# A change to a kernel

A Trainium2 kernel in Tile for eight cores. Each change is traced through the code before it is run; then its result is given, and at the end why.

## The inputs

From the reference program:

~~~python
D_MODEL = 1024
BATCH = 1
SEQ = 1024
DEPTH = 1
N_BRANCH = 4
MIX = D_MODEL // 4
ML_HEADS = 4
ML_DH = MIX // ML_HEADS
ML_CHUNK = 64
GLA_HEADS = 4
GLA_DH = MIX // GLA_HEADS
GLA_RANK = 16
GLA_TAU = 16.0
GLA_CHUNK = 16
CONF_WIDTH = 31
SC_WIDTH = 3
FFN_WIDTH = 3
FFN_HIDDEN = ((8 * D_MODEL // 3 + 255) // 256) * 256
EPS = 1e-6
IN_SPLITS = (
    ("ml_q", MIX), ("ml_k", MIX), ("ml_v", MIX), ("ml_o", MIX),
    ("ml_i", ML_HEADS), ("ml_f", ML_HEADS),
    ("gla_q", MIX), ("gla_k", MIX), ("gla_v", MIX), ("gla_r", MIX), ("gla_a", GLA_RANK),
    ("conf", 2 * MIX),
    ("sc", 3 * MIX),
    ("gate", N_BRANCH * D_MODEL),
)
IN_WIDTH = sum(w for _, w in IN_SPLITS)
kernel_name = "hybrid_gated_mlstm_gla_conformer_shortconv_block"
_drawn_inputs = setup_float32
def setup_float32(seed: int = 0) -> dict:
    key = jax.random.key(0)
    keys = list(jax.random.split(key, 40))
    def nrm(shape, scale):
        return jax.random.normal(keys.pop(), shape, jnp.float32) * scale
    L = DEPTH
    D = D_MODEL
    return {
        "x": nrm((BATCH, SEQ, D), 1.0),
        "c": nrm((BATCH, D), 1.0),
        "ada_w": nrm((L, D, 6 * D), 0.5 * D ** -0.5),
        "ada_b": nrm((L, 6 * D), 0.02),
        "tm_pre_g": 1.0 + nrm((L, D), 0.05),
        "tm_post_g": 1.0 + nrm((L, D), 0.05),
        "cm_pre_g": 1.0 + nrm((L, D), 0.05),
        "cm_post_g": 1.0 + nrm((L, D), 0.05),
        "w_in": nrm((L, D, IN_WIDTH), D ** -0.5),
        "ml_i_bias": nrm((L, ML_HEADS), 0.1),
        "ml_f_bias": 3.0 + nrm((L, ML_HEADS), 0.5),
        "ml_norm_g": 1.0 + nrm((L, MIX), 0.05),
        "w_ml_out": nrm((L, MIX, D), MIX ** -0.5),
        "gla_w_a2": nrm((L, GLA_RANK, MIX), GLA_RANK ** -0.5),
        "gla_a_bias": nrm((L, MIX), 0.1),
        "gla_norm_g": 1.0 + nrm((L, MIX), 0.05),
        "w_gla_out": nrm((L, MIX, D), MIX ** -0.5),
        "conf_dw_w": nrm((L, CONF_WIDTH, MIX), CONF_WIDTH ** -0.5),
        "conf_dw_b": nrm((L, MIX), 0.02),
        "conf_ln_g": 1.0 + nrm((L, MIX), 0.05),
        "conf_ln_b": nrm((L, MIX), 0.02),
        "w_conf_out": nrm((L, MIX, D), MIX ** -0.5),
        "conf_out_b": nrm((L, D), 0.02),
        "sc_dw_w": nrm((L, SC_WIDTH, MIX), SC_WIDTH ** -0.5),
        "w_sc_out": nrm((L, MIX, D), MIX ** -0.5),
        "merge_gate_b": nrm((L, N_BRANCH * D), 0.02),
        "w_o": nrm((L, D, D), D ** -0.5),
        "ffn_w_up": nrm((L, D, 2 * FFN_HIDDEN), D ** -0.5),
        "ffn_dw_w": nrm((L, FFN_WIDTH, 2 * FFN_HIDDEN), FFN_WIDTH ** -0.5),
        "ffn_w_down": nrm((L, FFN_HIDDEN, D), FFN_HIDDEN ** -0.5),
    }
def setup_float32(seed=0):
    import zlib
    import numpy as np
    out = dict(_drawn_inputs(seed))
    spreads = {}
    factors = {'tm_post_g': 3.828,
     'cm_pre_g': 2.903,
     'cm_post_g': 3.894,
     'ml_i_bias': 64.0,
     'ml_norm_g': 8.0,
     'gla_a_bias': 8.0,
     'gla_norm_g': 8.0,
     'conf_dw_b': 8.0,
     'conf_ln_g': 8.0,
     'conf_ln_b': 40.845,
     'conf_out_b': 29.215,
     'merge_gate_b': 8.0}
    for name, (base, spread) in spreads.items():
        noise = np.random.default_rng([zlib.crc32(name.encode()), seed]).standard_normal(out[name].shape)
        drawn = base * np.exp(spread * noise) if base else spread * noise
        out[name] = __import__('jax').numpy.asarray(drawn.astype(out[name].dtype))
    for name, factor in factors.items():
        out[name] = (out[name] * factor).astype(out[name].dtype)
    return out
def setup_inputs():
    return {k: jnp.asarray(v).astype(jnp.bfloat16) for k, v in setup_float32(0).items()}
~~~

## The kernel

This version passes the check below. Parts that the changes do not touch are left out, as marked.

~~~python
import numpy as np
import ml_dtypes
import concourse.bass as bass
import concourse.tile as tile
from concourse import mybir
from concourse import replica_groups as rgm
from concourse.libnrt import PhysicalAddress
BF = mybir.dt.bfloat16
F = mybir.dt.float32
I16 = mybir.dt.int16
A = mybir.ActivationFunctionType
O = mybir.AluOpType
X = mybir.AxisListType.X
ds = bass.ds
G8 = [list(range(8))]
EPS = 1e-6
NEG = -1e30
HW = 384
def input_shard_spec():
    return {
        "x": (None, ("core_a", "core_b", "hbm"), None),
        "c": (None, ("core_a", "core_b", "hbm")),
        "ada_w": (None, ("core_a", "core_b", "hbm"), None),
    }
# ... lines 25 to 45 left out
def kernel(tc, ins, outs):
    nc = tc.nc
    V, S, P, T = nc.vector, nc.scalar, nc.gpsimd, nc.tensor
# ... lines 49 to 54 left out
    with tc.sbuf_pool(name="sb", bufs=1) as sb, tc.psum_pool(name="ps", bufs=1) as ps:
        def psum(shape, dt, tag, bufs, name):
            return ps.tile(shape, dt, tag=tag, bufs=bufs, name=name)
        def mm(shape, name, dt=F):
            return psum(shape, dt, "mm", 4, name)
        def sm(shape, name, dt=F):
            return psum(shape, dt, "sm", 4, name)
        def t_(shape, dt, name, **k):
            return sb.tile(shape, dt, name=name, **k)
        live = []
        cap_now = [3.3]
        def ld(out, in_, cost=0.0, q=None, cap=None):
            cap = cap or cap_now[0]
            d = (q or nc.sync).dma_start(out=out, in_=in_)
            if cost:
                tot = 0.0
                for prev, c_ in reversed(live):
                    tot += c_
                    if tot >= cap:
                        tc.add_manual_dep(d.ins, prev.ins.name,
# ... lines 75 to 79 left out
        def v128(name):
            return ins[name][0, :].rearrange("(r c) -> r c", c=128)
# ... lines 82 to 115 left out
        def load_w1(j, cap=None):
            for k in (0, 4):
                ld(w1[j][:, k:k + 4], w_in[:, k:k + 4, ds(offs[j], 128)], 0.75, cap=cap)
        def load_wg(b):
            for k in (0, 4):
                ld(wg[b][:, k:k + 4], w_in[:, k:k + 4, ds(pid * 128 + 3352 + 1024 * b, 128)], 0.75)
        def row(r0, n, src, q=None):
            ld(R3[r0:r0 + n, :], src, q=q)
# ... lines 124 to 158 left out
        def a2a(dst, src, pat="R p S f -> S p R f"):
            with tc.collective(replica_groups=G8, shared_outs=[dst], sems=1) as cc:
                inc = cc.remote_dma_broadcast_einops(dst, src, remote_sem=cc.sems[0], rearrange=pat)
                cc.wait_inc(cc.sems[0], inc, acquire=[dst])
        def ag(dst, src):
            with tc.collective(replica_groups=G8, shared_outs=[dst], sems=1) as cc:
                inc = cc.remote_dma_broadcast_einops(dst, src, remote_sem=cc.sems[0], repeat="R p f -> S p R f")
                cc.wait_inc(cc.sems[0], inc, acquire=[dst])
        ET = mybir.EngineType
        with tc.manual_schedule(engines={ET.PE, ET.Activation, ET.DVE, ET.Pool}):
# ... lines 169 to 192 left out
            def mod_mm(w, n, name):
                pm = sm([128, 32], "pm" + name)
                for i in range(n):
                    T.matmul(pm[:, i:i + 1], w[:, 128 * i:128 * i + 128], cs[:], start=True, stop=True)
                mine = t_([128, n], F, "mm" + name)
                V.tensor_copy(mine[:], pm[:, 0:n])
                ev = t_([128, 8, n], F, "me" + name)
                res = t_([128, n], F, "mr" + name)
                def fin(bias):
                    V.tensor_reduce(out=res[:], in_=ev[:].rearrange("p r i -> p i r"), axis=X, op=O.add)
                    V.tensor_tensor(out=res[:], in0=res[:], in1=bias, op=O.add)
                return res, ev, mine, fin
            px = [mm([128, 4, 128], "px", BF) for _ in range(2)]
            def px_tr(i):
                for k in range(4):
                    T.transpose(px[i][:, k, :], xs[:, 512 * i + 128 * k:512 * i + 128 * k + 128], ident)
# ... lines 209 to 212 left out
            def to_cols(R, n, name):
                v = t_([128, n], F, name)
                pv = sm([128, n], "pv", BF)
                T.transpose(pv[:], R[0:n, :], ident[0:n, 0:n])
                V.tensor_copy(v[:], pv[:])
                return v
# ... lines 219 to 279 left out
            def diag(eng, i0):
                eng.tensor_tensor(out=dg[:, i0:i0 + 4, :], in0=ident.unsqueeze(1).to_broadcast([128, 4, 128]),
                                  in1=cw[:, i0:i0 + 4].unsqueeze(2).to_broadcast([128, 4, 128]), op=O.mult)
            for i0 in range(0, 28, 4):
                diag(P, i0)
            def modulate(k):
                o = hT[:, k // 2, :, k % 2, :]
                V.tensor_scalar(out=o, in0=o, scalar1=G1[:, k:k + 1], scalar2=SH1[:, k:k + 1], op0=O.mult, op1=O.add)
# ... lines 288 to 313 left out
            NS = (8, 8, 6)
            def load_dn(j, tags, after=None):
                n = 8 // len(tags)
                w = [t_([128, n, 1024], BF, f"w_dn{j}{i}", tag=tag) for i, tag in enumerate(tags)]
                for s4 in range(NS[j]):
                    r0 = 256 * s4 + 128 * j if j < 2 else 2048 + 128 * s4
                    d_ = ld(w[s4 // n][:, s4 % n], dn_d[r0:r0 + 128, :], 0.8)
                    if after is not None:
                        tc.add_manual_dep(d_.ins, after.ins.name,
                                          mybir.DependencyInfo(mybir.DependencyClass.Sync, mybir.DependencyReason.DATA), reason="behind the exchange")
                w_dn[j] = (lambda M, s4, cols: w[s4 // n][0:M, s4 % n, cols])
            def proj(w, h, name, k0=0, k1=8, p_=None):
                p_ = p_ or mm([128, 512], name)
                for kt in range(k0, k1):
                    T.matmul(toks(p_), w[:, kt, :], hT[:, kt // 2, 4 * h:4 * h + 4, kt % 2, :], start=kt == 0, stop=kt == 7)
                return p_
            def toks(p_):
                return p_[:].rearrange("p (s t) -> p s t", s=4)
# ... lines 332 to 334 left out
            def gate(b, h, k0=0, k1=8, p_=None):
                p_ = p_ or mm([128, 8, 64], "p2")
                for kt in range(k0, k1):
                    T.matmul(p_[:], wg[b][:, kt, :], hT[:, kt // 2, :, kt % 2, tsl[h]], start=kt == 0, stop=kt == 7)
                return p_
            def gate_fin(b, h, p2):
                S.activation(gs[b][:, h], p2[:], A.Tanh, scale=0.5, bias=hv[:, b:b + 1])
            def gblock(bh, extra=None):
                dst = [gr[b][:, h] for b, h in bh] + ([extra[0][:]] if extra else [])
                with tc.collective(replica_groups=G8, shared_outs=dst, sems=len(dst)) as cc:
                    incs = [cc.remote_dma_broadcast_einops(dst[i], gs[b][:, h], remote_sem=cc.sems[i], rearrange="R p S f -> S p R f") for i, (b, h) in enumerate(bh)]
                    if extra:
                        incs.append(cc.remote_dma_broadcast_einops(dst[-1], extra[1][:], remote_sem=cc.sems[len(bh)], repeat="R p f -> S p R f"))
                    for i in range(len(dst)):
                        cc.wait_inc(cc.sems[i], incs[i], acquire=[dst[i]])
            def a2a_many(pairs):
                with tc.collective(replica_groups=G8, shared_outs=[d[:] for d, _, _ in pairs], sems=len(pairs)) as cc:
                    incs = []
                    for i, (d, s_, kind) in enumerate(pairs):
                        kw = {"rearrange": "R p S f -> S p R f"} if kind else {"repeat": "R p f -> S p R f"}
                        incs.append(cc.remote_dma_broadcast_einops(d[:], s_[:], remote_sem=cc.sems[i], **kw))
                    for i, (d, _, _) in enumerate(pairs):
                        cc.wait_inc(cc.sems[i], incs[i], acquire=[d[:]])
# ... lines 358 to 369 left out
            def ab_step(k0, k1, js=(0, 1)):
                for kt in range(k0, k1):
                    if 0 in js and kt in (2, 3):
                        modulate(kt)
                    for i in [2 * j + h for j in js for h in range(2)]:
                        proj(w1[i // 2], i % 2, "p1", kt, kt + 1, pAB[i])
# ... lines 376 to 385 left out
            sxx = t_([128, 128], F, "sxx")
            S.activation(sxx[:], pxx[:], A.Copy)
            V.tensor_tensor(out=lf, in0=mn, in1=ll, op=O.subtract)
            V.tensor_tensor_scan(bl, ones4[:, 0:128], lf, 0.0, O.mult, O.add)
# ... lines 390 to 395 left out
            V.tensor_copy(sA[:, 0:4, :], toks(pAB[0]))
            S.activation(sA[:, 4:8, :], toks(pAB[1]), A.Copy)
            v1 = t_([128, 48], F, "v1")
            pv1 = sm([128, 32], "pv1", BF)
# ... lines 400 to 406 left out
            for i in range(2):
                T.matmul(pla[:, i, :], wa2[:, 128 * i:128 * i + 128], a_sb[:], start=True, stop=True)
            ab_step(4, 8, (1,))
            la = t_([128, 5, 2, 128], F, "la")
            for i in range(2):
                S.activation(la[:, 0, i, :], pla[:, i, :], A.Abs, bias=v1[:, 36 + i:37 + i])
            S.activation(la[:, 2], la[:, 0], A.Exp, scale=-1.0)
            S.activation(la[:, 3], la[:, 2], A.Ln, bias=1.0)
            for i in range(2):
                V.tensor_scalar(out=la[:, 1, i, :], in0=pla[:, i, :], scalar1=v1[:, 36 + i:37 + i], scalar2=0.0, op0=O.add, op1=O.min)
            V.tensor_tensor(out=ml_, in0=bl, in1=cm, op=O.add)
            V.tensor_copy(sB[:, 0:4, :], toks(pAB[2]))
            S.activation(sB[:, 4:8, :], toks(pAB[3]), A.Copy)
            a2a_many([(rA, sA, 1), (rB, sB, 1)])
            sc4 = t_([4, 16], F, "sc4")
# ... lines 422 to 428 left out
            pE = sm([128, 4, 128], "pE")
            T.matmul(pE[:], ident, negm.unsqueeze(1).to_broadcast([128, 4, 128]), start=True, stop=False)
            for h in range(4):
                T.matmul(pE[:, h, :], ndexp[:, 128 * h:128 * h + 128], cm, start=False, stop=h == 3)
            p20 = proj(w1[2], 0, "p1")
            pS = sm([128, 24], "pS")
            T.matmul(pS[:, 12:16], zz, d4, start=True, stop=True)
            T.matmul(pS[:, 0:12], ones4[:, 0:128], sc4[:, 0:12], start=True, stop=True)
            bg4 = bg[:].rearrange("p a (i s) -> p a i s", i=4)
            D3 = t_([128, 2, 320], F, "D3", tag="hx")
# ... lines 439 to 442 left out
            def decay(i):
                n = 32 * (i + 1)
                V.tensor_tensor(out=D3[:, :, o3[i]:o3[i] + n], in0=bg[:, :, n - 1:n].to_broadcast([128, 2, n]), in1=bg[:, :, 0:n], op=O.subtract)
            decay(3)
            S.activation(EkB[:, :, 192:320], D3[:, :, 192:320], A.Exp, scale=1.0 / 16)
            V.tensor_copy(zc[:], pS[:, 12:16])
            V.tensor_copy(pay[:, 129:137], pS[:, 0:8])
# ... lines 450 to 452 left out
            PW = t_([128, 4, 128], BF, "PW")
            for h in range(4):
                S.activation(PW[:, h, :], pE[:, h, :], A.Exp, bias=zc[:, h:h + 1])
            S.activation(sC[:, 0:4, 32:160], toks(p20), A.Copy)
            S.activation(sC[:, 1:5, 0:32], toks(p20)[:, :, 96:128], A.Copy)
            V.tensor_scalar(out=qzm[0:64, :, 0, :], in0=rA[0:64, 0:2, :], scalar1=0.125, scalar2=None, op0=O.mult)
            V.tensor_scalar(out=qzm[64:128, :, 1, :], in0=rA[64:128, 0:2, :], scalar1=0.125, scalar2=None, op0=O.mult)
# ... lines 460 to 484 left out
            for i in (2, 1, 0):
                decay(i)
            S.activation(EqA[:], D1[:].rearrange("p a i s -> p a (i s)"), A.Exp, scale=1.0 / 16)
            S.activation(EkA[:], D1[:].rearrange("p a i s -> p a (i s)"), A.Exp, scale=-1.0 / 16)
            payb = pay[:].bitcast(BF)
            pm_ = payb[:, 0:130].rearrange("p (a e) -> p a e", a=2)
            pg_ = payb[:, 130:258].rearrange("p (a e) -> p a e", a=2)
            S.activation(sC[:, 4:8, 32:160], toks(p21), A.Copy)
            S.activation(sC[:, 5:8, 0:32], toks(p21)[:, 0:3, 96:128], A.Copy)
            p30 = gate(3, 0, 0, 4)
            pSt = sm([128, 2, 130], "pSt")
            for a in range(2):
                T.matmul(pSt[:, a, :], ktm[:, 128 * a:128 * a + 128], vw[:, 2 * a:2 * a + 2, :], start=True, stop=True)
            V.tensor_copy(pm_[0:64], pSt[0:64, :, 0:65])
            V.tensor_copy(pm_[64:128], pSt[64:128, :, 65:130])
# ... lines 500 to 510 left out
            for a in range(2):
                T.matmul(pSg[:, a, :], kdt[:, a, :], vtg[:, 128 * a:128 * a + 128], start=True, stop=True)
            V.tensor_copy(pg_[0:64], pSg[0:64, :, 0:64])
            S.activation(pg_[64:128], pSg[64:128, :, 64:128], A.Copy)
            st = t_([128, 8, 140], F, "st", tag="la")
            a2a_many([(rC, sC, 1), (st, pay, 0)])
            stb = st[:].rearrange("p j c -> p (j c)").bitcast(BF).rearrange("p (j c) -> p j c", j=8)
            S.activation(EkB[:, :, 0:192], D3[:, :, 0:192], A.Exp, scale=1.0 / 16)
            S.activation(EqB[:], D2[:].rearrange("p a i s -> p a (i s)"), A.Exp, scale=1.0 / 16)
            S.activation(EqI[:], bg[:], A.Exp, scale=1.0 / 16)
            keep(S.preload_act_table_set("exp_and_others"))
            for i0 in range(28, 56, 4):
# ... lines 523 to 542 left out
            for a in range(2):
                T.matmul(pQ[:, a], rA[:, 2 + a, :], qzm[:, a], start=True, stop=True)
            pS2 = sm([128, 8], "pS2")
            T.matmul(pS2[:, 0:4], bl, d4, start=True, stop=True)
            T.matmul(pS2[:, 4:8], ml_, d4, start=True, stop=True)
            colv = t_([128, 8], F, "colv")
            S.activation(colv[:], pS2[:], A.Copy)
            ATm = t_([128, 4, 128], BF, "ATm")
            V.tensor_tensor(out=ATm[:], in0=pQ[:].rearrange("p a b t -> p (a b) t"), in1=PW[:], op=O.mult)
# ... lines 552 to 563 left out
            cth = t_([128, 2, 160], BF, "cth")
            S.activation(cth[:], rC[:, 2:4, :], A.Tanh, scale=0.5)
            pN = sm([128, 4, 65], "pN")
            for h in range(4):
                T.matmul(pN[:, h, :], ATm[:, h, :], vaug[:, h, :], start=True, stop=True)
            pG = sm([128, 2, 2, 128], "pG")
            for a in range(2):
                T.matmul(pG[:, a], kA[:, a, :], qA[:, a], start=True, stop=True)
            for a in range(2):
                for i in range(1, 4):
                    n = 32 * i
                    T.matmul(pG[0:n, a, :, n:n + 32], kB[:, a, o3[i - 1]:o3[i - 1] + n], qB[:, a, :, n - 32:n],
                             start=True, stop=True, skip_group_check=True)
            nI = t_([128, 4, 65], F, "nI")
            S.activation(nI[:], pN[:], A.Copy)
            sw = t_([128, 2, 130], BF, "sw")
            V.tensor_tensor(out=sw[:], in0=rC[:, 4:6, 30:160], in1=rC[:, 6:8, 30:160], op=O.mult)
# ... lines 581 to 586 left out
            scbg = t_([128, 2, 128], BF, "scbg")
            S.activation(scbg[:], pbg[:], A.Copy)
            og = t_([128, 4, 128], BF, "og")
            S.activation(og[:, 0:2], rA[:, 6:8, :], A.Tanh, scale=0.5)
            S.activation(og[:, 2:4], rB[:, 6:8, :], A.Tanh, scale=0.5)
            Xs = t_([128, 10, 8], F, "Xs")
            sv = st[:, :, 129:139].rearrange("p j c -> p c j")
            V.tensor_copy(Xs[:], sv)
            GM = t_([128, 10, 8], F, "GM")
# ... lines 596 to 604 left out
            L = t_([128, 6, 8], F, "Lw")
# ... lines 606 to 619 left out
            for i in range(4):
                S.activation(og[:, i, :], og[:, i, :], A.Identity, scale=hv[:, 4 + i:5 + i], bias=hv[:, 4 + i:5 + i])
            V.tensor_tensor(out=cs3[:, 3], in0=cs3[:, 1], in1=mlc, op=O.max)
            W2 = t_([128, 2, 8], F, "W2")
            V.tensor_copy(W2[0:64], W6[0:64, 0:4].rearrange("p (a b) j -> p a b j", b=2)[:, :, 0, :])
            V.tensor_copy(W2[64:128], W6[64:128, 0:4].rearrange("p (a b) j -> p a b j", b=2)[:, :, 1, :])
            prod = t_([128, 8, 258], BF, "prod")
            def prods(eng, c0, n, w_, j0, j1):
                nj = j1 - j0
                eng.tensor_tensor(out=prod[:, j0:j1, c0:c0 + 2 * n].rearrange("p j (a e) -> p j a e", a=2),
                                  in0=stb[:, j0:j1, c0:c0 + 2 * n].rearrange("p j (a e) -> p j a e", a=2),
                                  in1=w_[:, :, j0:j1].rearrange("p a j -> p j a").unsqueeze(3).to_broadcast([128, nj, 2, n]), op=O.mult)
            prods(P, 130, 64, W6[:, 4:6], 4, 8)
            prods(V, 130, 64, W6[:, 4:6], 0, 4)
# ... lines 634 to 645 left out
            def conv(i):
                for k in range(31):
                    T.matmul(pc[:, i, :], dg[:, 6 + 2 * k + i, :], cu[:, i, 2 + k:130 + k], start=k == 0, stop=k == 30)
# ... lines 649 to 662 left out
            GX = t_([128, 8, 128], BF, "GX")
            GS = t_([128, 8, 128], BF, "GS")
# ... lines 665 to 671 left out
            Cst = t_([128, 258], BF, "Cst")
            S.activation(Cst[:], pC[:], A.Copy)
            for i in range(2):
                S.activation(cd[:, i, :], pc[:, i, :], A.Identity, bias=v1[:, 38 + i:39 + i])
# ... lines 676 to 678 left out
            for h in range(4):
                a, b = h // 2, h % 2
                T.matmul(pX[:, h, :], qzm[:, a, b, :], Cst[:, 65 * a:65 * a + 65], start=True, stop=True)
            pO = sm([128, 4, 64], "pO")
            for h in range(4):
                a, b = h // 2, h % 2
                T.matmul(pO[:, h, :], ATg[:, h, :], vtg[:, 64 * h:64 * h + 64], start=True, stop=False)
                T.matmul(pO[:, h, :], qI[:, a, b, :], Cst[:, 130 + 64 * a:194 + 64 * a], start=False, stop=True)
            pct = sm([128, 2, 128], "pct", BF)
            for i in range(2):
                T.transpose(pct[:, i, :], cd[:, i, :], ident)
            H = t_([128, 8, 64], F, "H")
# ... lines 691 to 701 left out
            uc = t_([128, 2, 128], BF, "uc")
            def hpow(sl):
                V.tensor_reduce(out=hss[:, 0, sl], in_=hq[:, sl], axis=X, op=O.add)
                V.tensor_scalar(out=hs2[:, sl], in0=hss[:, 0, sl], scalar1=1.0 / 64, scalar2=EPS, op0=O.mult, op1=O.add)
                P.tensor_tensor(out=hss[:, 1, sl], in0=hs2[:, sl], in1=epsh[:, sl], op=O.pow)
            def hnorm(sl):
                V.tensor_tensor(out=Hn[:, sl], in0=H[:, sl], in1=hss[:, 1, sl].unsqueeze(2).to_broadcast([128, 4, 64]), op=O.mult)
            S.activation(hq[:, 4:8], pO[:], A.Square)
            S.activation(H[:, 4:8], pO[:], A.Copy)
            S.activation(GS[:], Gq[:].unsqueeze(2).to_broadcast([128, 8, 128]), A.Copy)
            V.tensor_tensor(out=hx[:, 1], in0=pX[:], in1=ex3[:, 1].unsqueeze(2).to_broadcast([128, 4, 65]), op=O.mult)
            V.tensor_tensor(out=hx[:, 0], in0=hx[:, 0], in1=hx[:, 1], op=O.add)
            V.bn_stats(bst[:], pct[:].rearrange("p a c -> p (a c)"))
            dn = hx[:, 0, :, 64:65].rearrange("p h o -> p (h o)")
            V.scalar_tensor_tensor(out=den[:, 0], in0=dn, scalar=-1.0, in1=dn, op0=O.mult, op1=O.max)
            V.bn_aggr(bag[:, 0:2], bst[:])
            V.tensor_tensor(out=den[:, 0], in0=den[:, 0], in1=ex3[:, 2], op=O.max)
            V.tensor_scalar(out=bag[:, 2:3], in0=bag[:, 1:2], scalar1=EPS, scalar2=None, op0=O.add)
            P.tensor_tensor(out=bag[:, 3:4], in0=bag[:, 2:3], in1=epsh[:, 0:1], op=O.pow)
            V.reciprocal(den[:, 1], den[:, 0])
            hpow(slice(4, 8))
            V.tensor_tensor(out=H[:, 0:4], in0=hx[:, 0, :, 0:64], in1=den[:, 1].unsqueeze(2).to_broadcast([128, 4, 64]), op=O.mult)
            S.activation(hq[:, 0:4], H[:, 0:4], A.Square)
            V.tensor_scalar(out=cn[:], in0=pct[:].rearrange("p a c -> p (a c)"), scalar1=bag[:, 0:1], scalar2=bag[:, 3:4],
                            op0=O.subtract, op1=O.mult)
            hpow(slice(0, 4))
            gate(1, 0, 3, 8, p10)
            gate_fin(1, 0, p10)
            p00 = gate(0, 0)
            pcn = sm([128, 2, 128], "pcn", BF)
            for i in range(2):
                T.transpose(pcn[:, i, :], cn[:, 128 * i:128 * i + 128], ident)
            for i in range(2):
                S.activation(cv[:, i, :], pcn[:, i, :], A.Identity, scale=hv[:, 8 + i:9 + i], bias=hv[:, 10 + i:11 + i])
            S.activation(ct2[:], cv[:], A.Tanh)
            gate_fin(0, 0, p00)
            def branch_t(b, w, u, t):
                py = mm([128, 8, 64], "py")
                for kt in range(8):
                    for i in range(2):
                        T.matmul(py[:, kt, :], w[:, i, 128 * kt:128 * kt + 128], u[:, i, t], start=i == 0, stop=(i == 1 and b != 2))
                    if b == 2:
                        T.matmul(py[:, kt, :], cob[:, 128 * kt:128 * kt + 128], ones[:, 0:64], start=False, stop=True)
                return py
            def gated_t(b, py, h):
                return V.scalar_tensor_tensor(out=mg[b][:, :, tsl[h]], in0=gr[b][:, h], scalar=0.0 if b < 2 and h else 1.0, in1=py[:], op0=O.add, op1=O.mult)
            y3 = branch_t(3, w_sc, us, tsl[0])
            p21 = gate(2, 1, 0, 4)
            V.tensor_tensor(out=og[:, 2:4], in0=og[:, 2:4], in1=rB[:, 6:8, :], op=O.mult)
            hnorm(slice(4, 8))
            hnorm(slice(0, 4))
            V.scalar_tensor_tensor(out=uc[:], in0=ct2[:], scalar=1.0, in1=cv[:], op0=O.add, op1=O.mult)
            def add_t(a, b, h):
                V.tensor_tensor(out=mg[a][:, :, tsl[h]], in0=mg[a][:, :, tsl[h]], in1=mg[b][:, :, tsl[h]], op=O.add)
            pu = sm([128, 4, 128], "pu", BF)
            for c in (1, 0):
                for i in (2 * c, 2 * c + 1):
                    T.transpose(pu[:, i, :], Hn[:, 2 * i:2 * i + 2, :].rearrange("p a b -> p (a b)"), ident)
            for c in (1, 0):
                V.tensor_tensor(out=uT[:, 2 * c:2 * c + 2], in0=pu[:, 2 * c:2 * c + 2], in1=og[:, 2 * c:2 * c + 2], op=O.mult)
            gated_t(3, y3, 0)
            bc = [128, 8, 64]
            GB = [t_([128, 8, 64], BF, f"GB{i}", tag=("D1", "PW", "ATm")[i]) for i in range(3)]
            for i, g_ in enumerate((Gp[:], G2[:], SH2)):
                S.activation(GB[i][:], g_.unsqueeze(2).to_broadcast(bc), A.Copy)
            mgd = mg[0]
            w_ = ((w_ml, uT[:, 0:2]), (w_gla, uT[:, 2:4]), (w_conf, uc))
            def branch(b, h):
                return branch_t(b, w_[b][0], w_[b][1], tsl[h])
            def merge(ys, h):
                gated_t(2, ys[0], h)
                last = gated_t(1, ys[1], h)
                add_t(2, 3, h)
                gated_t(0, ys[2], h)
                add_t(1, 2, h)
                add_t(0, 1, h)
                return last
            yA = [branch(2, 0), branch(1, 0)]
            gate(2, 1, 4, 8, p21)
            gate_fin(2, 1, p21)
            gblock([(2, 0), (1, 0), (0, 0), (2, 1)])
            yA.append(branch(0, 0))
            merge(yA, 0)
            p11 = gate(1, 1, 0, 4)
            keep(S.preload_act_table_set("natural_log_exp_and_others"))
            def warm_on(rhs, n):
                pw = sm([128, 512], "warm")
                for i in range(n):
                    T.matmul(pw[:], ident, rhs, start=True, stop=True)
            x1h = t_([128, 8, 128], BF, "x1h", tag="prod")
            h2a_ = t_([128, 2, 2, 8, 4, 64], BF, "h2a", tag="bigD")
            h2a = [h2a_[:, i] for i in range(2)]
            h2 = [[t_([128, 4, 64], BF, f"h2{h}{c}", tag=("EqA", "EkA")[c]) for c in range(2)] for h in range(2)]
            ysq = t_([128, 2, 8, 64], BF, "ysq", tag="hq")
            wx = t_([128, 2, 8, 64], BF, "wx", tag="sA")
            wy = t_([128, 2, 8, 64], BF, "wy", tag="sB")
            wr = t_([128, 2, 8, 64], BF, "wr", tag="x_own")
            x1g = t_([128, 2, 8, 64], BF, "x1g", tag="sC")
            rst = t_([128, 4, 2, 64], F, "rst")
            qd = t_([128, 2, 64], F, "qd")
            def w_o_part(p3, h, d0):
                for i in range(p3.shape[1]):
                    for kt in range(8):
                        T.matmul(p3[:, i, :], w_o[:, kt, 128 * (d0 + i):128 * (d0 + i) + 128], mgd[:, kt, tsl[h]], start=kt == 0, stop=kt == 7)
            def rstd(src, i, scale, bias):
                S.activation(rst[:, i, 0, :], src, A.Ln, scale=scale, bias=cbias[:, 0:1])
                if bias is None:
                    S.activation(rst[:, i, 1, :], rst[:, i, 0, :], A.Exp, scale=-0.5)
                else:
                    S.activation(rst[:, i, 1, :], rst[:, i, 0, :], A.Exp, scale=-0.5, bias=bias)
                return rst[:, i, 1, :]
            def rows_(r_, n=8):
                return r_.unsqueeze(1).to_broadcast([128, n, 64])
            def post_sq(h, p3):
                sls, n = [], 0
                for p_ in p3:
                    sls.append((p_, slice(n, n + p_.shape[1])))
                    n += p_.shape[1]
                for p_, sl in sls:
                    S.activation(ysq[:, h, sl], p_[:], A.Square)
                    V.tensor_tensor(out=wx[:, h, sl], in0=p_[:], in1=GX[:, sl, tsl[h]], op=O.mult)
                for p_, sl in sls:
                    V.tensor_tensor(out=wy[:, h, sl], in0=p_[:], in1=GB[0][:, sl], op=O.mult)
            def post(h):
                py_ = (sm if h else mm)([128, 64], "py_")
                pq = sm([128, 2, 64], "pq")
                pw_, pc_ = pq[:, 0, :], pq[:, 1, :]
                for p_, st_, sq in ((py_[:], ones, ysq), (pw_, None, ysq), (pc_, ones, wx)):
                    for k in range(8):
                        T.matmul(p_, GS[:, k, :] if st_ is None else st_, sq[:, h, k, :], start=k == 0, stop=k == 7)
                r1 = rstd(py_[:], h, 0.25 / 1024, cbias[:, 1:2])
                yield
                P.tensor_tensor(out=wr[:, h], in0=wy[:, h], in1=rows_(r1), op=O.mult)
                def ge1(b, p_):
                    S.activation(ge[:], p_[:], A.Exp, scale=-1.0, bias=hv[:, 12 + b:13 + b])
                    S.activation(ge[:], ge[:], A.Ln, bias=1.0)
                def ge2(b):
                    S.activation(gs[b][:, 1], ge[:], A.Exp, scale=-1.0, bias=cbias[:, 2:3])
                if h == 0:
                    ge1(1, p11)
                q = qd[:, h]
                V.tensor_tensor(out=q, in0=pw_, in1=r1, op=O.mult)
                V.scalar_tensor_tensor(out=q, in0=pc_, scalar=2.0, in1=q, op0=O.mult, op1=O.add)
                V.tensor_tensor(out=q, in0=q, in1=r1, op=O.mult)
                V.tensor_tensor(out=q, in0=q, in1=sxx[:, tsl[h]], op=O.add)
                V.tensor_scalar(out=q, in0=q, scalar1=0.0, scalar2=None, op0=O.max)
                r2 = rstd(q, 2 + h, 1.0 / 1024, None)
                if h == 0:
                    ge2(1)
                    ge1(0, p01)
                    ge2(0)
                V.tensor_tensor(out=x1h[:, :, tsl[h]], in0=wr[:, h], in1=xTo[:, :, tsl[h]], op=O.add)
                V.tensor_tensor(out=x1g[:, h], in0=x1h[:, :, tsl[h]], in1=GB[1][:], op=O.mult)
                for c in range(2):
                    ks = slice(4 * c, 4 * c + 4)
                    V.tensor_tensor(out=h2[h][c][:], in0=x1g[:, h, ks], in1=rows_(r2, 4), op=O.mult)
                    V.tensor_tensor(out=h2[h][c][:], in0=h2[h][c][:], in1=GB[2][:, ks], op=O.add)
                dst = [h2a[h][:, c].rearrange("p s k t -> p s (k t)") for c in range(2)]
                src = [h2[h][c][:].rearrange("p k t -> p (k t)") for c in range(2)]
                if h == 0:
                    dst += [gr[1][:, 1], gr[0][:, 1]]
                with tc.collective(replica_groups=G8, shared_outs=dst, sems=len(dst)) as cc:
                    incs = [cc.remote_dma_broadcast_einops(dst[c], src[c], remote_sem=cc.sems[c], repeat="R p f -> S p R f") for c in range(2)]
                    if h == 0:
                        for i in range(2):
                            incs.append(cc.remote_dma_broadcast_einops(dst[2 + i], gs[1 - i][:, 1], remote_sem=cc.sems[2 + i], rearrange="R p S f -> S p R f"))
                    for c in range(len(dst)):
                        cc.wait_inc(cc.sems[c], incs[c], acquire=[dst[c]])
            x1t = [t_([66, 1024], BF, f"x1t{h}", tag=("hx", "x1t1")[h]) for h in range(2)]
            def x1_tr(h):
                n = 62 if h == 0 else 66
                px1_ = sm([128, 8, 128], "px1", BF)
                for o_, t in ((0, slice(2, 64)),) if h == 0 else ((0, slice(64, 128)), (64, slice(0, 2))):
                    for d in range(8):
                        T.transpose(px1_[o_:o_ + t.stop - t.start, d, :], x1h[:, d, t], ident)
                S.activation(x1t[h][0:n, :], px1_[0:n].rearrange("p a b -> p (a b)"), A.Copy)
            p3a = [sm([128, n, 64], "p3") for n in (4, 3, 1)]
            for p_, d0 in zip(p3a, (0, 4, 7)):
# ... lines 880 to 882 left out
            post0 = post(0)
            next(post0)
            gate(1, 1, 6, 8, p11)
            p01 = gate(0, 1)
            ge = t_([128, 8, 64], F, "ge", tag="H")
            y3 = branch_t(3, w_sc, us, tsl[1])
            yB = [branch(b, 1) for b in (2, 1, 0)]
            for _ in post0:
                pass
            x1_tr(0)
            gated_t(3, y3, 1)
            behind = merge(yB, 1)
            load_dn(1, ["bigB0"], behind)
            load_dn(0, ["bigA0", "bigA1"], behind)
            v2 = to_cols(R2, 18, "v2")
            warm_on(x1g[:, 0], 2)
            def mid_b():
                p3b = [sm([128, 6, 64], "p3b"), sm([128, 2, 64], "p3b")]
                w_o_part(p3b[0], 1, 0)
                w_o_part(p3b[1], 1, 6)
                load_dn(2, ["w_o_s"])
                post_sq(1, p3b)
            U = [[t_([128, 1160], BF, f"U{j}{g}", tag=(f"w1_{j}", f"wg{j}")[g]) for g in range(2)] for j in range(3)]
            for j in range(3):
                for g in range(2):
                    V.memset(U[j][g][:, 0:66], 0.0)
                    V.memset(U[j][g][:, 1090:1092], 0.0)
            sa_tags = (("sA", "sB", "sC"), ("gr2", "gr3", "wg3"))
            ra_tags = (("rA", "rB", "rC"), ("x_own", "hTo", "mg0"))
            NT = (62, 66)
            def up_mm(h, j, between=None):
                M = 128
                pus = [mm([128, 8, 64], "pup") for g in range(2)]
                for i, (c, g) in enumerate(((0, 0), (0, 1), (1, 0), (1, 1)) if j == 0 else ((0, 0), (1, 0), (0, 1), (1, 1))):
                    for kt in range(4 * c, 4 * c + 4):
                        T.matmul(pus[g][0:M], w_up[:, kt, g, 128 * j:128 * j + M], h2a[h][:, c, :, kt % 4, :], start=kt == 0, stop=kt == 7)
                    if between and i == 1:
                        between()
                return pus
            def up_conv(h, j, pus):
                M = 128
                accs = []
                for g in range(2):
                    pu_ = pus[g]
                    u = U[j][g]
                    S.activation(u[0:M, 66:1090].rearrange("p (s t) -> p s t", s=8)[:, :, tsl[h]], pu_[0:M], A.Copy)
                    if h == 0:
                        base = u[0:M, 66:1090].rearrange("p (s t) -> p s t", s=8)
                        w_ = [base[:, :, 2 - k:64 - k] for k in range(3)]
                        nw, n = 8, 62
                    else:
                        w_ = [u[0:M, 2 - k:1154 - k].rearrange("p (w i) -> p w i", w=9)[:, :, 0:66] for k in range(3)]
                        nw, n = 9, 66
                    acc = t_([128, nw, n], BF, f"acc{h}{j}{g}", tag=f"gs{2 * (j % 2) + g}")
                    wv = v2[0:M, 9 * g + 3 * j:9 * g + 3 * j + 3]
                    a_ = acc[0:M]
                    S.activation(a_, w_[0], A.Copy, scale=wv[:, 2:3])
                    accs.append(acc)
                    yield
                    V.scalar_tensor_tensor(out=a_, in0=w_[1], scalar=wv[:, 1:2], in1=a_, op0=O.mult, op1=O.add)
                    V.scalar_tensor_tensor(out=a_, in0=w_[2], scalar=wv[:, 0:1], in1=a_, op0=O.mult, op1=O.add)
                return accs
            def run(g_):
                while True:
                    try:
                        next(g_)
                    except StopIteration as e:
                        return e.value
            def up(h, j):
                return run(up_conv(h, j, up_mm(h, j)))
            def up_act(h, j, accs):
                M = 128
                sl_ = t_(accs[0].shape, BF, f"sl{h}{j}", tag=f"gr{j % 2}")
                sa = t_([128, 8, NT[h]], BF, f"sa{h}{j}", tag=sa_tags[h][j])
                ra = t_([128, 8, NT[h]], BF, f"ra{h}{j}", tag=ra_tags[h][j])
                S.activation(sl_[0:M], accs[0][0:M], A.Silu)
                if h == 0:
                    V.tensor_tensor(out=sa[0:M], in0=sl_[0:M], in1=accs[1][0:M], op=O.mult)
                else:
                    V.tensor_tensor(out=sa[0:M, :, 0:64], in0=sl_[0:M, 1:9, 0:64], in1=accs[1][0:M, 1:9, 0:64], op=O.mult)
                    V.tensor_tensor(out=sa[0:M, :, 64:66], in0=sl_[0:M, 0:8, 64:66], in1=accs[1][0:M, 0:8, 64:66], op=O.mult)
                a2a(ra[:], sa[:])
                return ra
            fsq = t_([128, 8, 66], BF, "fsq", tag="hq")
            ob = [t_([128, 8, NT[h]], BF, f"ob{h}", tag=("EkB", "kB")[h]) for h in range(2)]
            ot = [[t_([128, 512], BF, f"ot{h}{c}", tag=(("xTo", "D1"), ("la", "PW"))[h][c]) for c in range(2)] for h in range(2)]
            hl = [h_.rearrange("p c s k t -> p (c s k t)").rearrange("p (s f) -> p s f", s=8) for h_ in h2a]
            wl = w_up[:].rearrange("p k g c -> p (k g c)")[:, 0:4096].rearrange("p (s f) -> p s f", s=8)
            land = ((hl[0][0:62], hl[0][64:126]), (hl[1][0:66], wl[0:66]))
            out_r = out[0, :, :].rearrange("(s t) f -> t s f", t=128)
            def gather0(dsts, srcs):
                with tc.collective(replica_groups=G8, shared_outs=dsts, sems=2, alternate_barrier_sems=True) as cc:
                    for arm in tc.SwitchCoreId([ET.Pool]):
                        me = arm.logical % 8
                        to = rgm.logical_to_physical_core_id(arm.logical - me, arm.node_id_4, trn_type="TRN2")
                        mask = rgm.get_dma_mask_from_physical(arm.pa.phys, to)
                        pa = PhysicalAddress.from_phys(to, node_id=arm.node_id_4)
                        for i in range(2):
                            cc.remote_dma(dsts[i][:, me, :], srcs[i], remote_sem=cc.sems[i], pid=pa.pnc, routing_id=pa.rid, dma_engine_mask=mask)
                        if me == 0:
# ... lines 983 to 988 left out
            def down_mm(h, acts, p_, d0, n_d):
                for d in range(d0, d0 + n_d):
                    for j in range(3):
                        M = 128
                        for s in range(NS[j]):
                            T.matmul(p_[:, d - d0, 0:NT[h]], w_dn[j](M, s, slice(128 * d, 128 * d + 128)), acts[j][0:M, s if j < 2 else (0, 2, 3, 4, 6, 7)[s], :],
                                     start=(j == 0 and s == 0), stop=(j == 2 and s == 5))
            rcol = t_([128, 2, 2], F, "rcol")
            def down_sq(h, p_, d0, n_d):
                n, sl = NT[h], slice(d0, d0 + n_d)
                S.activation(fsq[:, sl, 0:n], p_[:, :, 0:n], A.Square)
                V.tensor_tensor(out=ob[h][:, sl], in0=p_[:, :, 0:n], in1=Gc[:, sl].unsqueeze(2).to_broadcast([128, n_d, n]), op=O.mult)
            dps = {}
            def down_tr(h, d0, n_d):
                n = NT[h]
                if h not in dps:
                    dps[h] = ([sm([128, 4, 128], "po", BF) for _ in range(2)], sm([128, 8], "pqf"))
                po, pq = dps[h]
                for k in range(d0, d0 + n_d):
                    T.matmul(pq[0:n, 0:1], fsq[:, k, 0:n], ones[:, 0:1], start=k == 0, stop=k == 7)
                for d in range(d0, d0 + n_d):
                    T.transpose(po[d // 4][0:n, d % 4, :], ob[h][:, d, :], ident)
            def down_fin(h):
                n = NT[h]
                po, pq = dps[h]
                S.activation(rcol[0:n, h, 0:1], pq[0:n, 0:1], A.Ln, scale=1.0 / 1024, bias=cbias[0:n, 0:1])
                S.activation(rcol[0:n, h, 1:2], rcol[0:n, h, 0:1], A.Exp, scale=-0.5)
                hs = [po[c][0:n].rearrange("p a b -> p (a b)") for c in range(2)]
                V.scalar_tensor_tensor(out=ot[h][0][0:n], in0=hs[0], scalar=rcol[0:n, h, 1:2], in1=x1t[h][0:n, 0:512], op0=O.mult, op1=O.add)
                S.activation(ot[h][1][0:n], hs[1], A.Copy, scale=rcol[0:n, h, 1:2])
                V.tensor_tensor(out=ot[h][1][0:n], in0=ot[h][1][0:n], in1=x1t[h][0:n, 512:1024], op=O.add)
                gather0(list(land[h]), [ot[h][c][0:n] for c in range(2)])
                for c in range(2):
                    cs_ = slice(512 * c, 512 * c + 512)
                    fo = land[h][c]
                    if h == 0:
                        nc.sync.dma_start(out=out_r[2:64, :, cs_], in_=fo[0:62])
                    else:
                        nc.sync.dma_start(out=out_r[64:128, :, cs_], in_=fo[0:64])
                        nc.sync.dma_start(out=out_r[0:2, :, cs_], in_=fo[64:66])
            conv00 = up_conv(0, 0, up_mm(0, 0))
            next(conv00)
            next(conv00)
            mid_b()
            post1 = post(1)
            pus01 = up_mm(0, 1, lambda: next(post1))
            for _ in post1:
                pass
            keep(S.preload_act_table_set("silu_and_others"))
            actA = [up_act(0, 0, run(conv00)), up_act(0, 1, run(up_conv(0, 1, pus01))), up_act(0, 2, up(0, 2))]
            actB = [up_act(1, 0, up(1, 0)), up_act(1, 1, up(1, 1))]
            x1_tr(1)
            actB.append(up_act(1, 2, up(1, 2)))
            keep(S.preload_act_table_set("natural_log_exp_and_others"))
            pda = [mm([128, 4, 64], "pda") for _ in range(2)]
            for c in range(2):
                down_mm(0, actA, pda[c], 4 * c, 4)
                down_sq(0, pda[c], 4 * c, 4)
            down_tr(0, 0, 4)
            pdb = [mm([128, n, 66], "pdb") for n in (4, 2, 1, 1)]
            down_mm(1, actB, pdb[0], 0, 1)
            down_tr(0, 4, 4)
            down_fin(0)
            down_mm(1, actB, pdb[0][:, 1:4], 1, 3)
            down_sq(1, pdb[0], 0, 4)
            down_mm(1, actB, pdb[1], 4, 2)
            down_sq(1, pdb[1], 4, 2)
            down_tr(1, 0, 4)
            down_mm(1, actB, pdb[2], 6, 1)
            down_sq(1, pdb[2], 6, 1)
            down_tr(1, 4, 2)
            down_mm(1, actB, pdb[3], 7, 1)
            down_sq(1, pdb[3], 7, 1)
            down_tr(1, 6, 1)
            down_tr(1, 7, 1)
            down_fin(1)
~~~

## The check

Each version is built for the chip and then run in the instruction-level simulator with its race detector on. The run must end, and the outputs must be finite and agree with the reference within bounds. A version can fail by a data race, a semaphore race, a deadlock, NaN or inf, wrong values, a read of memory that it has not written, or a refusal by the build. The simulator fills memory that was never written with NaN and refuses most reads of bytes that still belong to an earlier tile. Tile gives a tile its slot at its first write; tiles of one tag take their slots in the order in which the code first writes them, while other ready work may be reordered; a deadlock over slots is found when the kernel is built.

## Change 1, to the kernel above

~~~diff
--- before.py
+++ after.py
@@ -735,8 +735,8 @@
                 S.activation(cv[:, i, :], pcn[:, i, :], A.Identity, scale=hv[:, 8 + i:9 + i], bias=hv[:, 10 + i:11 + i])
             S.activation(ct2[:], cv[:], A.Tanh)
             gate_fin(0, 0, p00)
-            def branch_t(b, w, u, t):
-                py = mm([128, 8, 64], "py")
+            def branch_t(b, w, u, t, pool=mm):
+                py = pool([128, 8, 64], "py")
                 for kt in range(8):
                     for i in range(2):
                         T.matmul(py[:, kt, :], w[:, i, 128 * kt:128 * kt + 128], u[:, i, t], start=i == 0, stop=(i == 1 and b != 2))
@@ -749,6 +749,7 @@
             p21 = gate(2, 1, 0, 4)
             V.tensor_tensor(out=og[:, 2:4], in0=og[:, 2:4], in1=rB[:, 6:8, :], op=O.mult)
             hnorm(slice(4, 8))
+            gated_t(3, y3, 0)
             hnorm(slice(0, 4))
             V.scalar_tensor_tensor(out=uc[:], in0=ct2[:], scalar=1.0, in1=cv[:], op0=O.add, op1=O.mult)
             def add_t(a, b, h):
@@ -759,15 +760,14 @@
                     T.transpose(pu[:, i, :], Hn[:, 2 * i:2 * i + 2, :].rearrange("p a b -> p (a b)"), ident)
             for c in (1, 0):
                 V.tensor_tensor(out=uT[:, 2 * c:2 * c + 2], in0=pu[:, 2 * c:2 * c + 2], in1=og[:, 2 * c:2 * c + 2], op=O.mult)
-            gated_t(3, y3, 0)
             bc = [128, 8, 64]
             GB = [t_([128, 8, 64], BF, f"GB{i}", tag=("D1", "PW", "ATm")[i]) for i in range(3)]
             for i, g_ in enumerate((Gp[:], G2[:], SH2)):
                 S.activation(GB[i][:], g_.unsqueeze(2).to_broadcast(bc), A.Copy)
             mgd = mg[0]
             w_ = ((w_ml, uT[:, 0:2]), (w_gla, uT[:, 2:4]), (w_conf, uc))
-            def branch(b, h):
-                return branch_t(b, w_[b][0], w_[b][1], tsl[h])
+            def branch(b, h, pool=mm):
+                return branch_t(b, w_[b][0], w_[b][1], tsl[h], pool)
             def merge(ys, h):
                 gated_t(2, ys[0], h)
                 last = gated_t(1, ys[1], h)
@@ -776,11 +776,10 @@
                 add_t(1, 2, h)
                 add_t(0, 1, h)
                 return last
-            yA = [branch(2, 0), branch(1, 0)]
+            yA = [branch(2, 0), branch(1, 0), branch(0, 0, sm)]
             gate(2, 1, 4, 8, p21)
             gate_fin(2, 1, p21)
             gblock([(2, 0), (1, 0), (0, 0), (2, 1)])
-            yA.append(branch(0, 0))
             merge(yA, 0)
             p11 = gate(1, 1, 0, 4)
             keep(S.preload_act_table_set("natural_log_exp_and_others"))
@@ -919,40 +918,33 @@
                     if between and i == 1:
                         between()
                 return pus
-            def up_conv(h, j, pus):
-                M = 128
-                accs = []
-                for g in range(2):
-                    pu_ = pus[g]
+            class Conv:
+                def __init__(self, h, j, pus):
+                    self.h, self.j, self.pus, self.accs, self.w = h, j, pus, [], []
+                def drain(self, g):
+                    h, j = self.h, self.j
                     u = U[j][g]
-                    S.activation(u[0:M, 66:1090].rearrange("p (s t) -> p s t", s=8)[:, :, tsl[h]], pu_[0:M], A.Copy)
+                    S.activation(u[:, 66:1090].rearrange("p (s t) -> p s t", s=8)[:, :, tsl[h]], self.pus[g][:], A.Copy)
                     if h == 0:
-                        base = u[0:M, 66:1090].rearrange("p (s t) -> p s t", s=8)
+                        base = u[:, 66:1090].rearrange("p (s t) -> p s t", s=8)
                         w_ = [base[:, :, 2 - k:64 - k] for k in range(3)]
                         nw, n = 8, 62
                     else:
-                        w_ = [u[0:M, 2 - k:1154 - k].rearrange("p (w i) -> p w i", w=9)[:, :, 0:66] for k in range(3)]
+                        w_ = [u[:, 2 - k:1154 - k].rearrange("p (w i) -> p w i", w=9)[:, :, 0:66] for k in range(3)]
                         nw, n = 9, 66
-                    acc = t_([128, nw, n], BF, f"acc{h}{j}{g}", tag=f"gs{2 * (j % 2) + g}")
-                    wv = v2[0:M, 9 * g + 3 * j:9 * g + 3 * j + 3]
-                    a_ = acc[0:M]
-                    S.activation(a_, w_[0], A.Copy, scale=wv[:, 2:3])
-                    accs.append(acc)
-                    yield
-                    V.scalar_tensor_tensor(out=a_, in0=w_[1], scalar=wv[:, 1:2], in1=a_, op0=O.mult, op1=O.add)
-                    V.scalar_tensor_tensor(out=a_, in0=w_[2], scalar=wv[:, 0:1], in1=a_, op0=O.mult, op1=O.add)
-                return accs
-            def run(g_):
-                while True:
-                    try:
-                        next(g_)
-                    except StopIteration as e:
-                        return e.value
-            def up(h, j):
-                return run(up_conv(h, j, up_mm(h, j)))
+                    acc = t_([128, nw, n], BF, f"acc{h}{j}{g}", tag=f"gs{2 * ((3 * h + j) % 2) + g}")
+                    S.activation(acc[:], w_[0], A.Copy, scale=v2[:, 9 * g + 3 * j + 2:9 * g + 3 * j + 3])
+                    self.accs.append(acc)
+                    self.w.append(w_)
+                def taps(self, g):
+                    a_, i = self.accs[g][:], 9 * g + 3 * self.j
+                    for k in (1, 2):
+                        V.scalar_tensor_tensor(out=a_, in0=self.w[g][k], scalar=v2[:, i + 2 - k:i + 3 - k], in1=a_, op0=O.mult, op1=O.add)
+                def act(self):
+                    return up_act(self.h, self.j, self.accs)
             def up_act(h, j, accs):
                 M = 128
-                sl_ = t_(accs[0].shape, BF, f"sl{h}{j}", tag=f"gr{j % 2}")
+                sl_ = t_(accs[0].shape, BF, f"sl{h}{j}", tag=f"gr{(3 * h + j) % 2}")
                 sa = t_([128, 8, NT[h]], BF, f"sa{h}{j}", tag=sa_tags[h][j])
                 ra = t_([128, 8, NT[h]], BF, f"ra{h}{j}", tag=ra_tags[h][j])
                 S.activation(sl_[0:M], accs[0][0:M], A.Silu)
@@ -1026,19 +1018,30 @@
                     else:
                         nc.sync.dma_start(out=out_r[64:128, :, cs_], in_=fo[0:64])
                         nc.sync.dma_start(out=out_r[0:2, :, cs_], in_=fo[64:66])
-            conv00 = up_conv(0, 0, up_mm(0, 0))
-            next(conv00)
-            next(conv00)
+            cv_ = Conv(0, 0, up_mm(0, 0))
+            cv_.drain(0)
+            cv_.taps(0)
+            cv_.drain(1)
             mid_b()
             post1 = post(1)
             pus01 = up_mm(0, 1, lambda: next(post1))
             for _ in post1:
                 pass
             keep(S.preload_act_table_set("silu_and_others"))
-            actA = [up_act(0, 0, run(conv00)), up_act(0, 1, run(up_conv(0, 1, pus01))), up_act(0, 2, up(0, 2))]
-            actB = [up_act(1, 0, up(1, 0)), up_act(1, 1, up(1, 1))]
-            x1_tr(1)
-            actB.append(up_act(1, 2, up(1, 2)))
+            cv_.taps(1)
+            acts = [[], []]
+            for h, j in ((0, 1), (0, 2), (1, 0), (1, 1), (1, 2)):
+                nx = Conv(h, j, up_mm(h, j) if (h, j) != (0, 1) else pus01)
+                nx.drain(0)
+                acts[cv_.h].append(cv_.act())
+                nx.drain(1)
+                nx.taps(0)
+                nx.taps(1)
+                cv_ = nx
+                if (h, j) == (1, 1):
+                    x1_tr(1)
+            acts[1].append(cv_.act())
+            actA, actB = acts
             keep(S.preload_act_table_set("natural_log_exp_and_others"))
             pda = [mm([128, 4, 64], "pda") for _ in range(2)]
             for c in range(2):
~~~

### Trace

1. Hunks in order.
 - `branch_t` gains `pool=mm`, and its tile becomes `pool([128, 8, 64], "py")`.
 - `gated_t(3, y3, 0)` moves up between the two `hnorm` calls. It touches `mg[3]`, `gr[3]` and the PSUM tile `y3`.
 - `branch` passes `pool` on.
 - `yA` now holds all three branches, the third in tag `sm`, issued before `gate(2, 1, 4, 8, p21)` and `gblock`.
 - The generator `up_conv`, with `run` and `up`, becomes class `Conv` (`drain`, `taps`, `act`). The `acc` tag becomes `gs{2*((3h+j)%2)+g}`.
 - The `sl_` tag becomes `gr{(3h+j)%2}`.
 - The final driver becomes a skewed loop over five (h, j) pairs.

2. `pool` names. `mm(shape, name, dt=F)` and `sm(shape, name, dt=F)` have one signature, so both accept the call. [8, 64] in fp32 is 512 values, 2048 bytes, one bank. The matmul operands and flags are unaltered; for b=0, each `kt` slice starts at i=0 and stops at i=1 before the next slice starts. The Trainium skill's PSUM page says a `first_mm` clears the written bits of the whole bank but not its data, so finished slices keep their values. Closed.

3. Does the moved `gated_t(3, y3, 0)` read anything not yet written? `y3 = branch_t(3, w_sc, us, tsl[0])` is printed above it. `gr[3][:, 0]` must arrive by an exchange. No exchange is issued between the new and the old place: the lines there are `hnorm`, `uc`, the `pu` transposes and the `uT` products. So whatever exchange filled `gr[3]` for the old place is already in program order at the new one. The lines that issue it are left out.

4. Can the move close a cycle on VectorE? `gated_t` waits for PE's `y3` and for `gr[3]`. PE's `y3` precedes the `pu` transposes, which are the first PE work here needing `hnorm`. `y3` reads `us` and `w_sc`, not `Hn`. The other dependency would be the slot of `mg[3]`, if its tag were shared with a tile that VectorE still reads later (`H`, `og`, `rB`). The tags of `mg` are left out; the printed tag "mg0" suggests own tags, but that is not proof. No printed line shows a conflict.

5. Tag `mm` around `yA`. Before `p11`, the possible holders are `y3`, `p21`, `yA[0]` and `yA[1]`: four tiles for four slots. `p10` and `p00` are released by their `gate_fin` calls, both before. The next `mm` tile is `p11`, which takes the slot of `y3`, whose last reader `gated_t(3, y3, 0)` is issued well above. Formerly the third branch took that slot and `p11` the slot of `p21`; now one tile fewer is asked for. Afterwards come `py_`, `p01`, the second `y3`, then three `yB`. With four live (`p11`, `py_`, `p01`, `y3`), `yB[0]` needs `py_` freed by the `Ln` in `rstd`, which ScalarE meets before it needs any `yB`. `yB[1]` needs `ge1(1, p11)`, whose matmuls precede it on PE. `yB[2]` needs `ge1(0, p01)`, which stands behind `r2`; `r2` depends on `pq`, finished on PE earlier. No cycle.

6. Tag `sm` with the extra tile. Preceding `sm` tiles with printed readers: `pO` (read by `hq` and `H`), `pct` (read by `cn`), `pcn` (read by `cv`), `pu` (read by the two `uT` products). All those readers are issued before the third branch's matmuls. The third branch needs `uT[:, 0:2]`, made by the last `uT` product, so `pu` is read out by then. Its own release is `gated_t(0, ys[2], 0)` in `merge`. Could the following `sm` tiles block that? `warm_on` is only called later, and `p3a` takes three whose matmuls read `mgd`, available only after the merge. Then `pq` is a fourth. The release of `py` waits on `gr[0]`, hence on `gblock`, hence on `gate_fin(2, 1, p21)`, which needs PE's `gate(2, 1, 4, 8, p21)`. That sits after branch(0, 0) on PE, but the branch does not wait for it. Order is acyclic. Lines 880 to 882 are left out, but they come behind `merge`.

7. `Conv` names. The methods close over `U`, `tsl`, `t_`, `v2` and `up_act`; `up_act` is defined after the class but before the first `act()` call. `run` and `up` have no printed user left. `cv_` differs from the tile `cv`.

8. Tap indices. Old: `wv = v2[:, 9g+3j : +3]`, with weights 2, 1, 0 for windows 0, 1, 2. New: `drain` uses column 9g+3j+2; in `taps`, k=1 uses i+1 and k=2 uses i+0. For g=1, j=2 that is columns 17, 16, 15 of 18. Equal values and shapes. For h=1 window w=8 ends at column 1091, inside the memset `1090:1092`; the left end starts at 0, inside `0:66`. Both as before.

9. Driver head. Two `next(conv00)` formerly meant drain 0, taps 0, drain 1. The new lines issue exactly that. After the silu preload, `cv_.taps(1)` completes (0,0), as `run(conv00)` did.

10. Loop by hand, `acc` slots. (0,0): gs0, gs1. (0,1): gs2, gs3. (0,2): gs0, gs1. (1,0): 3%2=1, gs2, gs3. (1,1): gs0, gs1. (1,2): gs2, gs3.
 - Trip (0,1): drain 0 writes gs2. Its former holder `gs[2]` was last read by the exchange of (2,1). Then `act()` of (0,0) reads gs0 and gs1, whose taps are all issued.
 - Trip (0,2): drain 0 writes gs0; the readers of acc00, Silu and the `sa` product, were issued in trip (0,1).
 - Trip (1,0): drain 0 writes gs2 of acc01, whose `act()` was in trip (0,2).
 - Trip (1,2): gs2 of acc10, acted on in trip (1,1).
 Is there a trip where drain 0 precedes the act of the same parity? No: `act()` inside a trip belongs to the tile of opposite parity. With the old tags, (0,2) and (1,0) would both have used gs0 and drain(0) would have waited on a later Silu on the same engine; the `3h+j` form avoids it.

11. `sl_` slots: gr0, gr1, gr0, gr1, gr0, gr1. Each reuse follows the earlier `sa` product by a whole trip. The first holders, `gr[0]` and `gr[1]`, end with `merge(yB, 1)`. Tags gr2, gr3 and wg3 for `sa` and all `ra` tags are unaltered, and `wx`, `wy`, `x1g` in sA to sC end in `post1`, before the first `act()`.

12. Cross-engine waits in a trip: ScalarE runs drain 0, Silu of the previous pair, drain 1. Silu needs taps issued on VectorE in the previous trip; VectorE then runs the `sa` product, then new taps. Neither waits on later work of the other. PE's `up_mm` takes two `mm` slots per trip, four in two trips; the older pair is freed by drains already issued. `up_mm(1, 0)` waits for `h2a[1]`, whose exchange on Pool precedes every `a2a`.

13. Order of exchanges on Pool: (0,0), (0,1), (0,2), (1,0), (1,1), (1,2), the same as before on every core. `x1_tr(1)` stands after trip (1,1), its sm bank free. `acts[cv_.h]` receives j=0, 1, 2 for h=0, then for h=1, with the last append after the loop, so `actA` and `actB` have three entries each in order.

14. Weighing: no fault is found. The riskiest new access is acc020's write into gs0 ahead of the current Silu; it closes by `acts[cv_.h].append(cv_.act())` in the trip before. What remains is the left-out tag of `mg[3]` and any long-lived `sm` tile. The forecast is that the version passes.

Verdict before the run: it passes the check (chance of passing: 86 in 100).

### Result

The version passed the check.

## Why change 1 passed

A near version deadlocked:

~~~text
concourse.bass_interp.DeadlockException: Deadlock detected!
Tile acc100_1661 (needed by I-1662, InstActivation from kernel.py::936) is waiting for a slot of tag 'gs0' of pool 'sb' (bufs=1); all of that tag's slots are held by acc020_1624.
Tile pup_1736 (needed by I-1745, InstMatmult from kernel.py::917) is waiting for a slot of tag 'mm' of pool 'ps' (bufs=4); all of that tag's slots are held by pup_1643, pup_1679, pup_1680, pup_1735.
If the tiles on a line above must be live at the same time, raise bufs= for their tag or give some of them another tag.
[cut]
~~~

From that version to this one:

~~~diff
--- before.py
+++ after.py
@@ -933,5 +933,5 @@
                         w_ = [u[:, 2 - k:1154 - k].rearrange("p (w i) -> p w i", w=9)[:, :, 0:66] for k in range(3)]
                         nw, n = 9, 66
-                    acc = t_([128, nw, n], BF, f"acc{h}{j}{g}", tag=f"gs{2 * (j % 2) + g}")
+                    acc = t_([128, nw, n], BF, f"acc{h}{j}{g}", tag=f"gs{2 * ((3 * h + j) % 2) + g}")
                     S.activation(acc[:], w_[0], A.Copy, scale=v2[:, 9 * g + 3 * j + 2:9 * g + 3 * j + 3])
                     self.accs.append(acc)
@@ -945,5 +945,5 @@
             def up_act(h, j, accs):
                 M = 128
-                sl_ = t_(accs[0].shape, BF, f"sl{h}{j}", tag=f"gr{j % 2}")
+                sl_ = t_(accs[0].shape, BF, f"sl{h}{j}", tag=f"gr{(3 * h + j) % 2}")
                 sa = t_([128, 8, NT[h]], BF, f"sa{h}{j}", tag=sa_tags[h][j])
                 ra = t_([128, 8, NT[h]], BF, f"ra{h}{j}", tag=ra_tags[h][j])
~~~

The skewed loop is the riskiest place. Each trip issues `nx.drain(0)` on ScalarE before `cv_.act()`, so the new `acc` claims its slot ahead of the previous pair's Silu.

This is safe only if consecutive pairs use different slots. `tag=f"gs{2 * ((3 * h + j) % 2) + g}"` numbers the six pairs 0 to 5, so first-buffer tags run gs0, gs2, gs0, gs2, gs0, gs2. From the second trip on, the slot claimed in a trip belonged to the pair acted on in the trip before.

The near version used `j % 2`, which repeats at the seam: (0, 2) and (1, 0) both give gs0. Its message says so: acc100_1661, needed by the activation I-1662, waits for gs0, held by acc020_1624. The last reader of acc020 is its Silu, which the code issues after `nx.drain(0)` on the same engine inside `tc.manual_schedule(...)`. Slot and queue order then form a cycle. The `mm` line is likely a consequence: `pup` tiles fill up behind the stalled drains.

The one-slot rule is in the message (`bufs=1`); the order comes from the code. The original kernel also had `j % 2`, but there `up_act(0, 2, up(0, 2))` finished issuing before `up(1, 0)` began. The deadlock is found at build, so nothing reaches a chip.

The trace in hindsight. The forecast was right. Step 10 decided it: it ran the slots of all six pairs and stated that under the old tags "(0,2) and (1,0) would both have used gs0" and that the drain would wait on a later Silu on the same engine, which is the cycle behind the `gs0` line of the near version's message. Steps 3, 4 and 6 rested partly on left-out lines: the exchange filling `gr[3]`, the tag of `mg[3]`, and any unprinted `sm` holder. The pass settles those doubts for the build and the simulator only.

To carry over. When a loop is skewed so that the next item's tile is first written before the previous item's last read on the same in-order engine, list the slot tags across the seam of the nested indices and check that consecutive items never share a one-slot tag.
